# A change to a kernel

A Trainium2 kernel in raw Bass. Each change is traced through the code before it is run; then its result is given, and at the end why.

## The inputs

From the reference program:

~~~python
D_MODEL = 1024
BATCH = 1
SEQ = 1024
DEPTH = 1
MIX_WIDTH = D_MODEL
RWKV_WIDTH = MIX_WIDTH // 2
RWKV_HEAD_DIM = 64
RWKV_HEADS = RWKV_WIDTH // RWKV_HEAD_DIM
RWKV_DECAY_LORA = 64
RWKV_AAA_LORA = 64
RWKV_GATE_LORA = 128
RWKV_GN_EPS = 64e-5
GLA_WIDTH = MIX_WIDTH - RWKV_WIDTH
GLA_HEADS = 4
GLA_DV = GLA_WIDTH // GLA_HEADS
GLA_DK = GLA_DV // 2
GLA_KEY_WIDTH = GLA_HEADS * GLA_DK
GLA_GATE_LORA = 16
GLA_GATE_TEMP = 16.0
GLA_CHUNK = 64
CONV_WIDTH = 3
PLE_DIM = 256
D_FF = -(-8 * D_MODEL // (3 * 256)) * 256
NORM_EPS = 1e-6
RWKV_SPLITS = (RWKV_WIDTH, 2 * RWKV_WIDTH, 3 * RWKV_WIDTH,
               3 * RWKV_WIDTH + 2 * RWKV_DECAY_LORA,
               3 * RWKV_WIDTH + 2 * RWKV_DECAY_LORA + RWKV_AAA_LORA)
RWKV_IN_WIDTH = RWKV_SPLITS[-1] + RWKV_GATE_LORA
GLA_SPLITS = (2 * GLA_KEY_WIDTH + GLA_WIDTH, 2 * GLA_KEY_WIDTH + 2 * GLA_WIDTH)
GLA_IN_WIDTH = GLA_SPLITS[-1] + 2 * GLA_GATE_LORA
IN_WIDTH = RWKV_IN_WIDTH + GLA_IN_WIDTH
GRID_W = 64
def setup_inputs(seed=0):
    out = dict(first_inputs(seed))
    for name, value in second_inputs(seed + 1).items():
        if name != "x":
            out[name + "_2"] = value
    return out
def setup_inputs(seed=0):
    import zlib
    import numpy as np
    out = dict(_drawn_inputs(seed))
    spreads = {}
    factors = {'rwkv_ln_b': 5.857,
     'gla_a_up': 3.0,
     'ple_gate_b': 8.0,
     'ctx_2': 6.264,
     'c_ctx_2': 3.003,
     'b_ada_2': 3.407,
     'norm1_g_2': 8.0,
     'norm2_g_2': 22.074,
     'dw_bias_2': 36.919,
     'conv_ln_g_2': 51.803,
     'conv_ln_b_2': 47.371,
     'rpb_2': 25.1,
     'final_g_2': 21.769}
    for name, (base, spread) in spreads.items():
        noise = np.random.default_rng([zlib.crc32(name.encode()), seed]).standard_normal(out[name].shape)
        drawn = base * np.exp(spread * noise) if base else spread * noise
        out[name] = __import__('jax').numpy.asarray(drawn.astype(out[name].dtype))
    for name, factor in factors.items():
        out[name] = (out[name] * factor).astype(out[name].dtype)
    return out
~~~

## The kernel

This version passes the check below. Parts that the changes do not touch are left out, as marked.

~~~python
import math
from contextlib import ExitStack
import numpy as np
import concourse.bass as bass
from concourse import mybir
F32 = mybir.dt.float32
F32R = mybir.dt.float32r
ALU = mybir.AluOpType
ACTF = mybir.ActivationFunctionType
AX = mybir.AxisListType
PART = 128
TOK = 1024
# ... lines 13 to 21 left out
NSUB = 16
# ... lines 23 to 86 left out
    inv = (np.float32(10000.0) ** (-np.arange(n, dtype=f) / n)).astype(f)
    tok = np.arange(TOK)
    ch = np.arange(64)
    p = np.where((ch < 32)[:, None], (tok // GRID)[None, :], (tok % GRID)[None, :]).astype(f)
    ang = (p * inv[ch % n][:, None]).astype(f)
    sign = np.where((ch % 32) < 16, -1.0, 1.0).astype(f)[:, None]
    c["rope_cos"] = np.tile(np.cos(ang), (2, 1)).astype(f)
    c["rope_sin"] = np.tile(np.sin(ang) * sign, (2, 1)).astype(f)
    c["swap"] = (s == (q ^ 16)).astype(f)
    cs = np.clip(np.arange(GRID) - WIN_C // 2, 0, GRID - WIN_C)
    inside = (np.arange(GRID)[None, :] >= cs[:, None]) & (np.arange(GRID)[None, :] < cs[:, None] + WIN_C)
    c["col_mask"] = np.tile(np.where(inside, 0.0, NEG).astype(f), (2, 1))
    return c
class Count:
    real = False
    def __init__(self, nc, name, step):
        self.sem, self.step, self.n, self.at = nc.alloc_semaphore(name), step, 0, {}
    def one(self, *name):
        self.n += 1
        if name:
            self.at[name] = self.n
        return self.sem, self.step
    def __getitem__(self, name):
        return self, self.at[name if isinstance(name, tuple) else (name,)] if self.real else 0
    def now(self):
        return self, self.n
class Mute:
    def __getattr__(self, name):
        return self
    def __call__(self, *a, **k):
        return self
class Engine(Count):
    def __init__(self, nc, name, eng):
        super().__init__(nc, name, 1)
        self.queue, self.e, self.seen = eng, Mute(), {}
    def wait_ge(self, *marks):
        for counter, n in marks:
            if counter.real and n > self.seen.get(counter, 0):
                self.seen[counter] = n
                self.e.wait_ge(counter.sem, n * counter.step)
    @property
    def c(self):
        self.wait_ge((self, self.n))
        return self.e
def two(x):
    return x.rearrange("p (h t) -> p h t", h=2)
def half(h):
    return slice(h * HALF, (h + 1) * HALF)
def blk(n):
    return slice(n * PART, (n + 1) * PART)
def rep(ap, n):
    return ap.unsqueeze(1).to_broadcast([ap.shape[0], n] + list(ap.shape[1:]))
def rep_mid(ap, n):
    return ap.unsqueeze(2).to_broadcast([ap.shape[0], ap.shape[1], n, ap.shape[2]])
def rep_last(ap, n):
    return ap.to_broadcast([ap.shape[0], ap.shape[1], n])
H01 = [slice(0, 64), slice(64, 128)]
class Columns:
    def __init__(self):
        self.rows, self.at, self.n = [], {}, 0
    def add(self, name, ap2d):
        self.at[name] = self.n
        r = 0
        while r < ap2d.shape[0]:
            k = min(ap2d.shape[0] - r, PART - self.n % PART)
            self.rows.append((self.n, k, ap2d[r:r + k, :]))
            self.n += k
            r += k
class Kernel:
    def __init__(self, nc, ins, out):
        self.nc, self.i, self.out = nc, ins, out
        self.counters = []
        self.pe = self.engine("pe", nc.tensor)
        self.act = self.engine("act", nc.scalar)
        self.dve = self.engine("dve", nc.vector)
        self.pool = self.engine("pool", nc.gpsimd)
        self.sp = self.engine("sp", nc.sync)
        self.engines = (self.pe, self.act, self.dve, self.pool, self.sp)
        self.t_misc, self.t_h, self.t_st, self.t_in = (self.transfer(n) for n in ("t_misc", "t_h", "t_st", "t_in"))
        self.t_n, self.t_z, self.t_keep = (self.transfer(n) for n in ("t_n", "t_z", "t_keep"))
        self.t_k, self.t_r = ([self.transfer(f"{n}{k}") for k in range(8)] for n in ("t_k", "t_r"))
        self.t_b = [self.transfer(f"t_b{k}") for k in range(4)]
        self.t_lat = [self.transfer(f"t_lat{k}") for k in range(2)]
        self.t_x = [self.transfer(f"t_x{k}") for k in range(3)]
        self.t_a = [self.transfer(f"t_a{k}") for k in range(4)]
        self.t_w = [self.transfer(f"t_w{n}") for n in range(2)]
        self.t_d = [self.transfer(f"t_d{n}") for n in range(2)]
        self.t_out = [self.transfer(f"t_out{n}") for n in range(2)]
        self.ps = nc.alloc_psum_tensor("ps", [PART, 8, HALF], F32)
        self.room, self.made, self.also = 0, 0, {}
        self.dram = {}
        for n, shape in (("h", (NBLK, PART, D)), ("rows", (4, D)), ("la", (NBLK, PART, 512)), ("sg", (2, NBLK + 1, PART, RW)), ("lo", (3, PART, TOK)),
                         ("nd", (2, LANES, PART, CH)), ("zd", (2, 8, 4, 2, 2, 16, 16)), ("v", (PART, 4, TOK)), ("y_gla", (PART, 4, TOK)),
                         ("rpb", (HEADS, RPB_R, GRID, PART))):
            self.dram[n] = nc.dram_tensor(f"{n}_dram", shape, F32, kind="Internal").ap()
    def engine(self, name, queue):
        e = Engine(self.nc, name, queue)
        self.counters.append(e)
        return e
    def transfer(self, name):
        t = Count(self.nc, name, 16)
        self.counters.append(t)
        return t
    def sb(self, name, shape, dt=F32):
        n = 4
        for s in shape[1:]:
            n *= s
        self.made += 1
        t = self.nc.alloc_sbuf_tensor_at(f"{name}_{self.made}", shape, dt, offset=self.base + self.room)
        self.room += -(-n // 32) * 32
        assert self.base + self.room <= self.nc.sbuf_usable_end, (name, self.room)
        return t
    def meet(self, me, name, *more):
        me.at["end", name] = me.n
        if more:
            self.also[name] = more
        me.wait_ge(*(other["end", name] for other in self.engines), *self.also.get(name, ()))
    def col(self, name, k=0, rows=PART):
        at = self.cols_at[name] + k
        return self.cols[0:rows, at:at + 1]
    def bank2(self, j, m=PART, w=HALF):
        return self.ps[0:m, 2 * (j % 2):2 * (j % 2) + 2, 0:w]
    def setup(self, stack):
        self.plan()
    def block1(self):
        self.programs(False)
    def block2(self):
        self.programs(True)
    def programs(self, real):
        Count.real = real
        for c in self.counters:
            c.n = 0
        for e in self.engines:
            e.seen = {}
            e.e = e.queue if real else Mute()
        for program in (self.sp_program, self.pe_program, self.act_program, self.dve_program, self.pool_program):
            program()
    def plan(self):
        i, sb = self.i, self.sb
        c = Columns()
        for n in ("norm_mix_pre", "norm_mix_post", "norm_ffn_pre", "norm_ffn_post", "norm_ple", "ple_gate_b",
                  "rwkv_a0", "rwkv_k_k", "rwkv_k_a", "rwkv_ln_w", "rwkv_ln_b", "norm1_g_2", "norm2_g_2",
                  "b_ada_2", "dw_bias_2", "conv_ln_g_2", "conv_ln_b_2"):
            c.add(n, i[n].rearrange("a (n p) -> (a n) p", p=PART))
        c.add("rwkv_r_k", i["rwkv_r_k"].rearrange("a (n two) p -> (a n) (two p)", two=2))
        mu = i["rwkv_mu"]
        c.add("mu", mu[:, 0:3 * RW + PART].rearrange("a (n p) -> (a n) p", p=PART))
        c.add("mu_g", mu[:, 1728:1856])
        c.add("mu_a", mu[:, 1664:1728])
        c.add("gla_norm", i["gla_norm"])
        c.add("conv", i["gla_conv"].rearrange("a w b (n p) -> (a w b n) p", p=PART))
        c.add("dw", i["dw_kernel_2"].rearrange("a w (n p) -> (a w n) p", p=PART))
        c.add("final_g", i["final_g_2"].rearrange("(n p) -> n p", p=PART))
        c.add("c_2", i["c_2"].rearrange("a (n p) -> (a n) p", p=PART))
        c.add("c_ctx", i["c_ctx_2"].rearrange("(n p) -> n p", p=PART))
        self.columns, self.cols_at, self.nt = c, c.at, -(-c.n // PART)
        self.base = -(-self.nc.sbuf_base // 32) * 32
        self.cols = sb("cols", [PART, self.nt * PART])
        self.ident, self.ones = sb("ident", [PART, PART]), sb("ones", [PART, PART])
        self.st = sb("small", [PART, 3, 64])
        self.mod, self.gain, self.cc = sb("mod", [PART, 48, 2]), sb("gain", [PART, 3, DC]), sb("cc", [PART, DC, 2])
        self.x_y, self.eps = sb("x_y", [PART, NBLK]), sb("eps", [PART, 1])
        r0 = self.room
        self.rows = sb("rows", [PART, self.nt, PART])
        self.room = self.r0 = r0
        self.plan_block1()
        self.plan_tail()
    def plan_block1(self):
# ... lines 255 to 285 left out
        self.g_VT = sb("g_VT", [PART, NSUB, 2, PART])
# ... lines 287 to 328 left out
        self.ZZ, self.ZZ2 = [sb("s_ZZ", [PART, 4, 2, 2, CH]) for k in range(2)], sb("s_ZZ2", [PART, LANES, 2, CH])
# ... lines 330 to 336 left out
        self.VT = sb("s_VT", [PART, NSUB, 4, CH])
# ... lines 338 to 475 left out
        sp, w = self.sp, blocks[j]
# ... lines 477 to 487 left out
    def split_low(self, eng, tag, ring, blocks, j):
        n = blocks[j].shape[0] // PART * blocks[j].shape[1]
        eng.wait_ge(self.act[tag, "wh", j])
        if j >= 2:
            eng.wait_ge(self.pe[tag, j - 2])
        eng.e.tensor_tensor(ring[2][j % 2][:, 0:n], ring[0][j % 2][:, 0:n], ring[1][j % 2][:, 0:n].bitcast(F32), ALU.subtract) \
            .then_inc(*eng.one(tag, "wl", j))
# ... lines 495 to 556 left out
        sp = self.sp
# ... lines 558 to 616 left out
    def gla_in_sp(self):
        sp, i, blocks = self.sp, self.i, self.gla_blocks()
# ... lines 619 to 636 left out
        sp.e.dma_start(self.dram["rpb"].rearrange("h r q c -> (h r) q c"), rep(self.rp[:], GRID)).then_inc(*self.t_h.one("rpb"))
# ... lines 638 to 640 left out
        sp.e.dma_start(self.dram["la"].rearrange("n p c -> p n c"), self.g_la[:]).then_inc(*self.t_misc.one("la"))
# ... lines 642 to 650 left out
        after = {(j, 1): (lambda t=j - 2: decays(t)) for j in range(2, 6)}
        after[0, 1] = lambda: self.over_pe("x", NBLK, self.x_w[0][:].rearrange("p a b -> p (a b)"))
# ... lines 653 to 745 left out
    def gla_scan_sp(self):
        sp, i, la = self.sp, self.i, self.dram["la"]
# ... lines 748 to 760 left out
    def gla_chunk(u):
        return (u, NSUB - 1 - u)
# ... lines 763 to 781 left out
    def gla_scan_pe(self):
# ... lines 783 to 792 left out
        for u in range(-2, NSUB):
            n, g = u + 1, u + 2
            if g < NSUB:
                self.gla_sums_pe(g, 0)
            if 0 <= n < NSUB:
                self.gla_scores_pe(n, 0)
            if g < NSUB:
                self.gla_sums_pe(g, 1)
            if u >= 0:
# ... lines 802 to 812 left out
                for d in range(2) if u + 1 < NSUB else ():
# ... lines 814 to 818 left out
            if 0 <= n < NSUB:
# ... lines 820 to 846 left out
    def gla_scan_act(self):
# ... lines 848 to 866 left out
        for u in range(-2, NSUB):
            n, g = u + 1, u + 2
            if 0 <= u < NSUB - 1:
# ... lines 870 to 874 left out
            if g < NSUB:
                exps(g, 0)
            if 0 <= n < NSUB:
                keys(n, 0)
            if g < NSUB:
# ... lines 880 to 884 left out
            if 0 <= n < NSUB:
# ... lines 886 to 893 left out
    def gla_scan_dve(self):
# ... lines 895 to 911 left out
        for u in range(-2, NSUB):
# ... lines 913 to 915 left out
            if 0 <= n < NSUB:
                scores(n, 0)
            for d in range(2) if g < NSUB else ():
# ... lines 919 to 924 left out
            if 0 <= u < NSUB - 1:
# ... lines 926 to 928 left out
            if u >= NBLK:
                dve.wait_ge(pe["g_oo", u], act["g_o", NSUB - 1 - u])
# ... lines 931 to 977 left out
    def rwkv_in_sp(self):
        sp, blocks = self.sp, self.rwkv_blocks()
# ... lines 980 to 982 left out
        sp.e.dma_start(self.dram["y_gla"], self.g_o[:]).then_inc(*self.t_keep.one("y_gla"))
# ... lines 984 to 986 left out
        sp.e.dma_start(self.dram["lo"][0], self.r_wlo[:]).then_inc(*self.t_st.one())
        sp.e.dma_start(self.dram["lo"][1, 0:CH], self.r_alo[:]).then_inc(*self.t_st.one())
        sp.e.dma_start(self.dram["lo"][2], self.r_sglo[:]).then_inc(*self.t_st.one("lo"))
# ... lines 990 to 994 left out
        after = {(j, 1): (lambda g=g: self.ada_sum_pe(g)) for g, j in zip(range(4, 11), (3, 5, 6, 8, 10, 11, 13))}
        after[0, 1] = lambda: self.over_pe("xr", NBLK, self.r_sh[1][:])
# ... lines 997 to 1041 left out
    def rwkv_prep_sp(self):
        sp, i, sg = self.sp, self.i, self.dram["sg"]
        sp.e.dma_start(self.dram["v"], self.rkv[:, 8:12, :]).then_inc(*self.t_keep.one("v"))
        sp.wait_ge(self.dve["mod_rows"])
        sp.e.dma_start(self.dram["rows"].rearrange("r (c p) -> c r p", p=PART), self.mod_rows[:].rearrange("c (r p) -> c r p", p=PART)) \
            .then_inc(*self.t_b[0].one("rows"))
        for dst, src in ((self.r_wlo2[:], self.dram["lo"][0]), (self.r_alo2[:], self.dram["lo"][1, 0:CH]), (self.r_hsel[:], i["k_head_sel"]),
# ... lines 1049 to 1073 left out
        for c in range(4):
            pe.wait_ge(self.dve["kk_sq", c])
            self.token_sums_pe((self.r_t1, self.r_t2)[c % 2][:], self.r_hsel[:], 16 * c, NBLK, "kk_sums", c)
        for c in range(4):
            if c:
                pe.wait_ge(self.dve["kk", c - 1])
            self.over_pe("kk%d" % c, NBLK, self.r_t2)
            if c:
                pe.wait_ge(self.act["av", c - 1])
            for h in range(2):
                mm = pe.e.matmul(ps[:, h, :], self.r_aup[:, blk(c)], self.r_alo2[:, half(h)], start=True, stop=True)
            mm.then_inc(*pe.one("av", c))
        self.meet(pe, "rwkv_prep")
    def rwkv_prep_act(self):
        act = self.act
        for n in range(NBLK):
            act.wait_ge(self.dve["sg", n])
            act.e.activation(self.r_sg[:, n % 2], self.r_sg[:, n % 2], ACTF.Sigmoid).then_inc(*act.one("sg", n))
        self.rsqrt_act("kk", 64)
        for c in range(4):
            act.wait_ge(self.pe["av", c])
            if c:
                act.wait_ge(self.dve["bb", c - 1])
            act.e.activation(two(self.r_a[:]), self.ps[:, 0:2, :], ACTF.Sigmoid, bias=self.col("rwkv_a0", c)).then_inc(*act.one("av", c))
        self.meet(act, "rwkv_prep")
    def rwkv_prep_dve(self):
        dve, kb = self.dve, self.A
        dve.e.memset(self.r_wup[:], 0.0).then_inc(*dve.one("wup0"))
        dve.wait_ge(self.pe["mod_rows"])
        dve.e.tensor_copy(self.mod_rows[:], self.ps[0:DC, 5, :]).then_inc(*dve.one("mod_rows"))
        dve.wait_ge(self.t_misc["r_small"])
        for n in range(NBLK):
            b = n % 2
            dve.wait_ge(self.pe["sg", n])
            if n >= 2:
                dve.wait_ge(self.t_st["sg", n - 1])
            dve.e.tensor_tensor(self.r_sg[:, b], self.ps[:, 2 * b:2 * b + 2, :], self.r_w0[:], ALU.add).then_inc(*dve.one("sg", n))
        ka = self.cols_at["rwkv_k_a"]
        dve.e.tensor_scalar(self.r_omka[:], self.cols[:, ka:ka + 4], -1.0, 1.0, ALU.mult, ALU.add).then_inc(*dve.one())
        for c in range(4):
            kk, k, t = kb[:, c, :], self.rkv[:, 4 + c, :], (self.r_t1, self.r_t2)[c % 2]
            dve.c.tensor_scalar(kk, k, self.col("rwkv_k_k", c), None, ALU.mult).then_inc(*dve.one())
            if c >= 2:
                dve.wait_ge(self.pe["kk_sums", c - 2])
            dve.c.tensor_tensor(t[:], kk, kk, ALU.mult).then_inc(*dve.one("kk_sq", c))
        self.rsqrt_dve("kk", 64, [self.pe["kk_sums", 3]], ALU.max, 1e-24)
        for c in range(4):
            kk, bb, k = kb[:, c, :], kb[:, 4 + c, :], self.rkv[:, 4 + c, :]
            self.over_dve("kk%d" % c, self.st[:, 1, 16 * c:16 * c + 16].rearrange("p (b h) -> p b h", h=2), self.r_t2)
            dve.wait_ge(self.pe["kk%d" % c, "over"])
            dve.c.tensor_tensor(two(kk), two(kk), self.ps[:, 6:8, :], ALU.mult).then_inc(*dve.one("kk", c))
            dve.wait_ge(self.act["av", c])
            dve.c.tensor_tensor(bb, kk, self.r_a[:], ALU.mult).then_inc(*dve.one())
            dve.c.tensor_scalar(self.r_t1[:], self.r_a[:], self.col("rwkv_k_a", c), self.r_omka[:, c:c + 1], ALU.mult, ALU.add).then_inc(*dve.one("bb", c))
            dve.c.tensor_tensor(k, k, self.r_t1[:], ALU.mult).then_inc(*dve.one())
        self.meet(dve, "rwkv_prep")
    def rwkv_scan_sp(self):
        sp, i, sg, pe, dve = self.sp, self.i, self.dram["sg"], self.pe, self.dve
        for t, n in ((self.tri[:].rearrange("p a b -> p (a b)"), i["k_tri"]), (self.gram_mask[:].rearrange("p a b c -> p (a b c)"), i["k_gram_mask"]),
                     (self.lev_mask[:].rearrange("p a b c -> p (a b c)"), i["k_lev_mask"][:, 4 * 2 * CH:]), (self.eye[:], i["k_stack_eye"]),
                     (self.eye16[:].rearrange("p d b c -> p (d b c)"), i["k_eye16"])):
            sp.e.dma_start(t, n).then_inc(*self.t_misc.one("r_const"))
        self.meet(sp, "rwkv_const", self.t_misc["r_const"])
        nd, zd = self.dram["nd"], self.dram["zd"]
        sp.e.dma_start(self.sig[:], sg[:, 0].rearrange("d p c -> p d c")).then_inc(*self.t_in.one("sig", 0))
        for n in range(NSUB):
            if n % 2 == 0 and n // 2 + 1 < NBLK:
                t = n // 2 + 1
                sp.wait_ge(pe["cum", t - 1, 1])
                sp.e.dma_start(self.sig[:], sg[:, t].rearrange("d p c -> p d c")).then_inc(*self.t_in.one("sig", t))
            sp.wait_ge(dve["nm", n, 1])
            sp.e.dma_start(nd[n % 2].rearrange("l p c -> p l c"), self.NM[n % 3][:, :, 0, :]).then_inc(*self.t_n.one("out", n))
            sp.wait_ge(self.t_n["out", n])
            for k in range(8):
                for d in range(2):
                    sp.e.dma_start(self.N16[4 * k:4 * k + 4, d], nd[n % 2, 4 * d:4 * d + 4, 16 * k:16 * k + 16, 16 * (k % 4):16 * (k % 4) + 16]) \
                        .then_inc(*self.t_n.one("in", n))
            sp.wait_ge(dve["x16", n])
            sp.e.dma_start(zd[n % 2].rearrange("k x d w i c -> (k x) (d w i c)"), self.Z16[:].rearrange("p d w i c -> p (d w i c)")) \
                .then_inc(*self.t_z.one("out", n))
# ... lines 1154 to 1162 stand in the diff
    def fb(self, d, b):
        return self.ps[:, 4 * d + b, :].rearrange("p (l t) -> p l t", t=PART)
    def heads_pe(self, d, b, wide, at, terms, *name):
        pe = self.pe
        for x in range(4):
            for H in H01:
                for n, (lhsT, rhs) in enumerate(terms):
                    r, at_x = rhs(4 * d + x, H), x * wide + at
                    mm = pe.e.matmul(self.ps[H, 4 * d + b, at_x:at_x + r.shape[-1]], lhsT(4 * d + x, H), r, start=(n == 0), stop=(n == len(terms) - 1))
        mm.then_inc(*pe.one(*name))
    def cum_pe(self, t):
        pe = self.pe
        pe.wait_ge(self.t_in["sig", t])
        for d in range(2):
            for x in range(4):
                mm = pe.e.matmul(self.ps[:, 4 * d + 2 + x // 2, (x % 2) * 256:(x % 2) * 256 + 256], self.sig[:, d, blk(x)], self.tri[:, d, :],
                                 start=True, stop=True)
            mm.then_inc(*pe.one("cum", t, d))
    def rwkv_scan_pe(self):
        pe, act, dve, ps = self.pe, self.act, self.dve, self.ps
        self.meet(pe, "rwkv_const", self.t_misc["r_const"])
        for b in range(NSUB):
            for x in range(4):
                for H in H01:
                    tr = pe.e.matmul(ps[H, b // 2, (b % 2) * 256 + x * CH:(b % 2) * 256 + (x + 1) * CH], self.rkv[H, 8 + x, b * CH:(b + 1) * CH],
                                     self.eye[H, :], start=True, stop=True)
        tr.then_inc(*pe.one("VT"))
        pe.wait_ge(act["VT"])
        self.cum_pe(0)
        for u in range(-2, NSUB):
            n, m = u + 2, u + 1
            if u >= 0:
                tok = [w[0] // CH for w in self.gla_where(u // 2, u % 2)]
                S, XT, AR, BKT, MM, NM = self.S[u % 2], self.XT[u % 2], self.AR[u % 3], self.BKT[u % 3], self.MM[u % 3], self.NM[u % 3]
                v = lambda l, H: self.VT[H, tok[l // 4], l % 4, :]
                for d in range(2):
                    pe.wait_ge(dve["scaled", u, d])
                    if u % 2 == 0 and u // 2 + 1 < NBLK:
                        pe.wait_ge(act["Ei", u // 2 + 1, d])
                    elif u:
                        pe.wait_ge(act["U", u - 1, d])
                    self.heads_pe(d, 2, CH, 0, ((lambda l, H: MM[H, l, 0, :], v), (lambda l, H: AR[H, l, 0, :], lambda l, H: S[H, l, :])), "rh", u, d)
            if n < NSUB:
                AR_n = self.AR[n % 3]
                for w, name in ((0, "gb"), (1, "gk")):
                    for d in range(2):
                        pe.wait_ge(dve["pr", n, d])
                        if u >= 0:
                            pe.wait_ge(dve["xt", u, d])
                        elif u == -1:
                            pe.wait_ge(act["BKT", 0, d])
                        self.heads_pe(d, w, PART, 0, ((lambda l, H: self.BK[H, l, w, :], lambda l, H: AR_n[H, l].rearrange("p a b -> p (a b)")),), name, n, d)
            if u >= 0:
                for d in range(2):
                    pe.wait_ge(act["Rn", u, d], dve["xt", u, d])
                    self.heads_pe(d, 2, CH, 256, ((lambda l, H: XT[H, l, :], lambda l, H: self.Rn[H, l, :]),), "uu", u, d)
            if n < NSUB:
                for d in range(2):
                    pe.wait_ge(dve["nm", n, d])
                    for x in range(4):
                        for w in range(2):
                            for H in H01:
                                tr = pe.e.matmul(ps[H, 4 * d, x * PART + w * CH:x * PART + (w + 1) * CH], self.BK[H, 4 * d + x, w, :], self.eye[H, :],
                                                 start=True, stop=True)
                    tr.then_inc(*pe.one("tr", n, d))
            if u >= 0:
                for d in range(2):
                    pe.wait_ge(act["U", u, d])
                    if u:
                        pe.wait_ge(dve["y", u - 1, d])
                    self.heads_pe(d, 3, CH, 0, ((lambda l, H: BKT[H, l, 1, :], v), (lambda l, H: BKT[H, l, 0, :], lambda l, H: self.U[H, l, :])), "ss", u, d)
            if 0 <= m < NSUB:
                NM_m, ZZ, ZZ2 = self.NM[m % 3], self.ZZ[m % 2], self.ZZ2
                pe.wait_ge(self.t_z["in", m])
                for d in range(2):
                    if n < NSUB:
                        pe.wait_ge(act["BKT", n, d])
                    else:
                        pe.wait_ge(dve["xt", u, d])
                    self.heads_pe(d, 0, CH, 0, ((lambda l, H: NM_m[H, l, 0, :], lambda l, H: ZZ[H, l % 4, l // 4, 0, :]),), "p4", m, d)
            if u >= 0:
                for d in range(2):
                    pe.wait_ge(dve["S", u, d])
                    self.heads_pe(d, 3, CH, 0, ((lambda l, H: S[H, l, :], lambda l, H: AR[H, l, 1, :]), (v, lambda l, H: MM[H, l, 1, :]),
                                                (lambda l, H: self.U[H, l, :], lambda l, H: NM[H, l, 1, :])), "yy", u, d)
            if 0 <= m < NSUB:
                for d in range(2):
                    pe.wait_ge(dve["t4", m, d])
                    if n < NSUB:
                        pe.wait_ge(dve["mm", n, d])
                    for x in range(4):
                        for H in H01:
                            pe.e.matmul(ps[H, 4 * d + 1, x * PART:x * PART + CH], ZZ[H, x, d, 1, :], self.T[H, 4 * d + x, :], start=True, stop=True)
                            mm = pe.e.matmul(ps[H, 4 * d + 1, x * PART + CH:(x + 1) * PART], self.T[H, 4 * d + x, :], ZZ[H, x, d, 1, :],
                                             start=True, stop=True)
                    mm.then_inc(*pe.one("l4", m, d))
            if u % 2 and (u + 3) // 2 < NBLK:
                if u >= 0:
                    pe.wait_ge(act["U", u, 1], dve["y", u, 1])
                else:
                    pe.wait_ge(act["Ei", 0, 1])
                self.cum_pe((u + 3) // 2)
            if 0 <= m < NSUB:
                for d in range(2):
                    pe.wait_ge(dve["zz", m, d])
                    self.heads_pe(d, 0, CH, 0, ((lambda l, H: NM_m[H, l, 0, :], lambda l, H: ZZ2[H, l, 0, :]),), "p5", m, d)
                for d in range(2):
# ... lines 1270 to 1275 stand in the diff
        self.meet(act, "rwkv_const")
        act.wait_ge(pe["VT"])
        for b in range(8):
            act.e.activation(self.VT[:, 2 * b:2 * b + 2], ps[:, b, :].rearrange("p (b x c) -> p b x c", b=2, c=CH), ACTF.Copy).then_inc(*act.one("VT"))
        def exps(t):
            for d in range(2):
                cum = ps[:, 4 * d + 2:4 * d + 4, :].rearrange("p b (l x t) -> p (b l) x t", l=2, x=2)
                act.wait_ge(pe["cum", t, d])
                if t:
                    act.wait_ge(dve["pr", 2 * t - 1, d])
                act.e.activation(self.Ex[:, L[d]], cum[:, :, 1, :], ACTF.Exp).then_inc(*act.one())
                act.e.activation(self.En[:, L[d]], cum[:, :, 0, :], ACTF.Exp, scale=-1.0).then_inc(*act.one())
# ... lines 1288 to 1293 stand in the diff
                    act.e.activation(self.Rn[:, L[d]], self.hb(d, 2), ACTF.Copy, scale=-1.0).then_inc(*act.one("Rn", u, d))
                for d in range(2):
                    act.wait_ge(pe["uu", u, d])
                    act.e.activation(self.U[:, L[d]], self.hb(d, 2, 256), ACTF.Copy).then_inc(*act.one("U", u, d))
            if u + 2 < NSUB:
                for d in range(2):
                    act.wait_ge(pe["tr", u + 2, d])
                    act.e.activation(self.BKT[(u + 2) % 3][:, L[d]].rearrange("p l w c -> p l (w c)"), self.fb(d, 0), ACTF.Copy) \
                        .then_inc(*act.one("BKT", u + 2, d))
            if u % 2 and (u + 3) // 2 < NBLK:
                exps((u + 3) // 2)
        self.meet(act, "rwkv_scan")
    def rwkv_scan_pool(self):
        pool = self.pool
        for x in (self.S[0][:], self.B[:, 0:4, :], self.ZZ[0][:], self.ZZ[1][:]):
            pool.e.memset(x, 0.0).then_inc(*pool.one())
        self.meet(pool, "rwkv_const")
        self.meet(pool, "rwkv_scan")
    def substitute_dve(self, n):
        dve = self.dve
        dve.wait_ge(self.t_n["in", n])
        if n:
            dve.wait_ge(self.t_z["out", n - 1])
        dve.c.tensor_copy(self.Z16[:, :, 1], self.eye16[:]).then_inc(*dve.one())
        N, Z = self.N16[:, 0], self.Z16[:, 0, 1]
        def both(x, second, first, rest):
            return bass.AP(tensor=x.tensor, offset=x.offset + first, ap=[x.ap[0], [second - first, 2]] + rest)
        for s in range(15):
            p, q, k = 15 - s, s, 15 - s
            zn, nn = 512, 256
            part = self.tmp16[:, 0:2 * k * (s + 1)].rearrange("p (d i c) -> p d i c", d=2, i=k)
            rows = both(Z, zn + (q + 1) * 16, p, [[16, k], [1, s + 1]])
            pivot = both(Z, zn + q * 16, p * 16 + p, [[0, k], [1, s + 1]])
            col = both(N, nn + (q + 1) * 16 + q, p, [[16, k], [0, s + 1]])
            dve.c.tensor_tensor(part, col, pivot, ALU.mult).then_inc(*dve.one())
            dve.c.tensor_tensor(rows, rows, part, ALU.subtract).then_inc(*dve.one())
        dve.c.tensor_copy(self.Z16[:, :, 0], self.Z16[:, :, 1].rearrange("p d i c -> p d c i")).then_inc(*dve.one("x16", n))
    def rwkv_scan_dve(self):
        pe, act, dve, ps = self.pe, self.act, self.dve, self.ps
        L = [slice(0, 4), slice(4, 8)]
        rkv, kb = self.rkv, self.A
        dve.e.memset(self.last[:], 1.0).then_inc(*dve.one())
        self.meet(dve, "rwkv_const", self.t_misc["r_const"])
        for d in range(2):
            dve.at["scaled", 0, d] = dve.n
        def products(n):
            t, AR, F = n // 2, self.AR[n % 3], self.F[n % 3]
            where = self.gla_where(t, n % 2)
            for d in range(2):
                tok, s = where[d]
                tc, W = slice(s * CH, (s + 1) * CH), slice(tok, tok + CH)
                last = s * CH + (CH - 1 if d == 0 else 0)
                dve.wait_ge(act["Ei", t, d])
                if n >= 3:
                    dve.wait_ge(pe["yy", n - 3, d])
                if n:
                    dve.wait_ge(pe["tr", n - 1, d])
                dve.c.tensor_tensor(F[:, L[d]], self.last[:, L[d]], self.Ei[:, L[d], last:last + 1], ALU.mult).then_inc(*dve.one())
                dve.e.tensor_tensor(AR[:, L[d], 0], kb[:, 0:4, W], self.Ex[:, L[d], tc], ALU.mult).then_inc(*dve.one())
                dve.e.tensor_tensor(self.BK[:, L[d], 0], kb[:, 4:8, W], self.En[:, L[d], tc], ALU.mult).then_inc(*dve.one())
                dve.e.tensor_tensor(AR[:, L[d], 1], rkv[:, 0:4, W], self.Ei[:, L[d], tc], ALU.mult).then_inc(*dve.one())
                dve.e.tensor_tensor(self.BK[:, L[d], 1], rkv[:, 4:8, W], self.En[:, L[d], tc], ALU.mult).then_inc(*dve.one())
                dve.c.tensor_copy(self.last[:, L[d]], self.Ei[:, L[d], last:last + 1]).then_inc(*dve.one("pr", n, d))
        products(0)
        for u in range(-2, NSUB):
            n, m = u + 2, u + 1
            if n < NSUB:
                for w, to, name in ((0, self.NM[n % 3], "nm"), (1, self.MM[n % 3], "mm")):
                    for d in range(2):
                        dve.wait_ge(pe[("gb", "gk")[w], n, d])
                        dve.e.tensor_tensor(to[:, L[d]].rearrange("p l a b -> p l (a b)"), self.fb(d, w),
                                            rep(self.gram_mask[:, d].rearrange("p a b -> p (a b)"), 4), ALU.mult).then_inc(*dve.one(name, n, d))
            if u >= 0:
                S, Sn = self.S[u % 2], self.S[(u + 1) % 2]
                for d in range(2):
                    dve.wait_ge(pe["ss", u, d])
                    dve.e.tensor_tensor(Sn[:, L[d]], S[:, L[d]], self.hb(d, 3), ALU.add).then_inc(*dve.one("S", u, d))
                if m < NSUB:
                    for d in range(2):
                        dve.wait_ge(dve["S", u, d])
                        dve.e.tensor_tensor(Sn[:, L[d]], Sn[:, L[d]], rep_last(self.F[m % 3][:, L[d]], CH), ALU.mult).then_inc(*dve.one("scaled", m, d))
            if 0 <= m < NSUB:
# ... lines 1376 to 1384 left out
            if 0 <= m < NSUB:
                for d in range(2):
                    dve.wait_ge(pe["l4", m, d])
                    dve.e.tensor_tensor(self.ZZ2[:, L[d]], self.ZZ[m % 2][:, :, d],
                                        self.fb(d, 1).rearrange("p l (w c) -> p l w c", w=2), ALU.subtract).then_inc(*dve.one("zz", m, d))
# ... lines 1390 to 1395 left out
            if u + 3 < NSUB:
                products(u + 3)
            if n < NSUB:
                self.substitute_dve(n)
        self.meet(dve, "rwkv_scan")
    def rwkv_out_sp(self):
        sp, i = self.sp, self.i
        for dst, src in ((self.r_hones[:], i["k_head_ones"]), (self.r_hsel2[:], i["k_head_sel"]), (self.r_gup[:], i["rwkv_g_up"][0]),
                         (self.r_sglo2[:], self.dram["lo"][2])):
            sp.e.dma_start(dst, src).then_inc(*self.t_misc.one("ro"))
        sp.e.dma_start(self.rkv[:, 8:12, :], self.dram["v"]).then_inc(*self.t_keep.one("v_back"))
        sp.e.dma_start(self.B[:, 4:8, :], self.dram["y_gla"]).then_inc(*self.t_in.one("y_gla_back"))
# ... lines 1408 to 1416 left out
    def low_in_place(self, eng, low, x, high, *name):
        eng.e.tensor_tensor(low, x, high.bitcast(F32), ALU.subtract).then_inc(*eng.one(*name))
# ... lines 1419 to 1516 left out
    def row_sp(self, dst, src, counter, name):
        self.sp.e.dma_start(dst[:], src.to_broadcast([PART, D])).then_inc(*counter.one(name))
# ... lines 1519 to 1559 left out
        sp, i = self.sp, self.i
# ... lines 1561 to 1628 left out
        sp, pe = self.sp, self.pe
# ... lines 1630 to 1809 left out
    def ple_sp(self):
        sp, i, pe = self.sp, self.i, self.pe
# ... lines 1812 to 1820 left out
        self.row_sp(self.g5, self.dram["rows"][0:1, :], self.t_b[3], "g5")
        for t in range(NBLK):
# ... lines 1823 to 1827 left out
            sp.e.dma_start(self.dram["h"][t], self.H[:, t, :]).then_inc(*self.t_h.one("h3", t))
# ... lines 1829 to 2021 left out
    def mixers2_sp(self):
        sp, i, pe, act, dve = self.sp, self.i, self.pe, self.act, self.dve
# ... lines 2024 to 2035 left out
        for h in range(HEADS):
            src = bass.AP(tensor=self.dram["rpb"].tensor, offset=h * RPB_R * GRID * PART + GRID - 1,
# ... lines 2038 to 2074 left out
        after = {(j, 0): (lambda j=j: self.context_product_pe(j)) for j in range(12, 20)}
        after[0, 0] = lambda: self.hx_turn_pe(NBLK - 2)
        after[1, 0] = lambda: self.hx_turn_pe(NBLK - 1)
        after[1, 1] = self.context_pe
# ... lines 2079 to 2232 left out
        sp = self.sp
# ... lines 2234 to 2387 left out
    def mix2_sp(self):
        sp, i = self.sp, self.i
        self.row_sp(self.g1_row, self.dram["rows"][1:2, :], self.t_b[0], "g1_row")
        self.row_sp(self.g7, self.dram["rows"][2:3, :], self.t_b[1], "g7")
        for t in range(NBLK):
            sp.e.dma_start(self.H2[:, t, :], self.dram["h"][t]).then_inc(*self.t_r[t].one("h3", t))
# ... lines 2394 to 2485 left out
    def mlp2_sp(self):
        w1, w2 = self.i["w_mlp1_2"][0], self.i["w_mlp2_2"][0]
        def rows():
            self.row_sp(self.g2_row, self.dram["rows"][3:4, :], self.t_b[2], "g2_row")
# ... lines 2490 to 2537 left out
        sp, out = self.sp, self.out.rearrange("b (n p) c -> n p (b c)", p=PART)
# ... lines 2539 to 2560 left out
~~~

## The check

Each version is built for the chip and then run in the instruction-level simulator with its race detector on. The run must end, and the outputs must be finite and agree with the reference within bounds. A version can fail by a data race, a semaphore race, a deadlock, NaN or inf, wrong values, a read of memory that it has not written, or a refusal by the build. The simulator fills memory that was never written with NaN and refuses most reads of bytes that still belong to an earlier tile.

## Change 1, to the kernel above

~~~diff
--- before.py
+++ after.py
@@ -1154,9 +1154,7 @@
             sp.wait_ge(self.t_z["out", n])
             if n >= 2:
                 sp.wait_ge(pe["l4", n - 2, 1], dve["zz", n - 2, 1])
-            for k in range(8):
-                sp.e.dma_start(self.ZZ[n % 2][16 * k:16 * k + 16, :, :, :, 16 * (k % 4):16 * (k % 4) + 16].rearrange("i x d w c -> i (x d w) c"),
-                               zd[n % 2, k].rearrange("x d w i c -> i (x d w) c")).then_inc(*self.t_z.one("in", n))
+            self.inverse_back(sp, n, range(0, 8, 2))
         self.meet(sp, "rwkv_scan")
     def hb(self, d, b, at=0):
         return self.ps[:, 4 * d + b, at:at + 256].rearrange("p (l t) -> p l t", t=CH)
@@ -1270,6 +1268,11 @@
                     pe.wait_ge(dve["t5", m, d])
                     self.heads_pe(d, 1, CH, 0, ((lambda l, H: self.T[H, l, :], lambda l, H: ZZ2[H, l, 1, :]),), "l5", m, d)
         self.meet(pe, "rwkv_scan")
+    def inverse_back(self, eng, n, ks):
+        zd = self.dram["zd"]
+        for k in ks:
+            eng.e.dma_start(self.ZZ[n % 2][16 * k:16 * k + 16, :, :, :, 16 * (k % 4):16 * (k % 4) + 16].rearrange("i x d w c -> i (x d w) c"),
+                            zd[n % 2, k].rearrange("x d w i c -> i (x d w) c")).then_inc(*self.t_z.one("in", n))
     def rwkv_scan_act(self):
         pe, act, dve, ps = self.pe, self.act, self.dve, self.ps
         L = [slice(0, 4), slice(4, 8)]
@@ -1288,6 +1291,11 @@
                 act.e.activation(self.Ei[:, L[d]], cum[:, :, 0, :], ACTF.Exp).then_inc(*act.one("Ei", t, d))
         exps(0)
         for u in range(-2, NSUB):
+            if 0 <= u + 1 < NSUB:
+                act.wait_ge(self.t_z["out", u + 1])
+                if u >= 1:
+                    act.wait_ge(pe["l4", u - 1, 1], dve["zz", u - 1, 1])
+                self.inverse_back(act, u + 1, range(1, 8, 2))
             if u >= 0:
                 for d in range(2):
                     act.wait_ge(pe["rh", u, d])
~~~

### Trace

1. The diff, hunk by hunk.
- `rwkv_scan_sp`: the loop of eight DMAs `zd[n % 2, k]` to `self.ZZ[n % 2]` becomes `self.inverse_back(sp, n, range(0, 8, 2))`, so k = 0, 2, 4, 6. It touches DRAM `zd`, SBUF `ZZ`, counter `t_z`.
- New `inverse_back(eng, n, ks)`: the same DMA on `eng`, with `t_z.one("in", n)`.
- `rwkv_scan_act`: at the head of each trip, for u+1 in 0..15, waits on `t_z["out", u + 1]`, from u = 1 also on `pe["l4", u - 1, 1]` and `dve["zz", u - 1, 1]`, then issues k = 1, 3, 5, 7 from the scalar queue.

2. Operands and coverage. Evens and odds together give k = 0..7, and source and destination slices are unchanged. Block k fills partitions 16k..16k+15 and columns 16(k%4)..+16, so the two queues write disjoint partitions. The Trainium skill's DMA page allows plain copies from SP and ACT alike; `zd` and `ZZ` are DRAM and SBUF, both F32, with no cast. Legal. The zeros around the blocks come from the pool memsets of `ZZ[0]` and `ZZ[1]`, and ACT passes `self.meet(act, "rwkv_const")`, which waits for the pool's end mark, before its first DMA. That closes.

3. Could the new ACT waits make a cycle? At u = -1 ACT waits for `out` 0, which needs `x16` 0 from DVE trip u = -2. That trip needs `products(0)` and `products(1)`, both with t = 0 and served by `exps(0)` before the ACT loop, and the `gb`/`gk` products of PE. At general u, `out` u+1 needs `x16` u+1 at the end of DVE trip u-1, after `products(u + 2)`, which needs `Ei` for t = (u+2)//2. For u = 2 that is t = 2, made by `exps(2)` at the end of ACT trip 1. So it precedes. `l4` u-1 is issued in PE trip u-2, and `zz` u-1 in DVE trip u-2. No cycle appears among the printed lines.

4. Re-use of `ZZ`. For n = u+1, slot n%2, the earlier holder is n-2 = u-1. ACT at u = 1 handles n = 2 and waits for `l4` 0 and `zz` 0; SP at n = 2 waits for `l4` 0, `zz` 0. Both name the same marks, each with d = 1, and d = 1 follows d = 0 on its engine. The guard on the last readers of `ZZ` that are printed is carried over.

5. Now the numbers of `t_z`. `one` does `self.n += 1` and `self.at[name] = self.n` when the programs are generated, not when the DMA runs. `programs` resets `c.n = 0` and then runs `self.sp_program, self.pe_program, self.act_program, self.dve_program, self.pool_program` in that order. With no other printed use of `t_z`, the SP program before the change gives out n = 9n+1, in n = 9n+9. What does the changed one give?
SP program: n = 0: `out` is 1, four `in` calls give 2..5, so at["in", 0] = 5. n = 1: `out` 6, `in` 10. n = 7: `out` 36, `in` 40. n = 15: `out` 76, `in` 80. The rule is out 5n+1, in 5n+5.
ACT program: begins at 80, so its n = 0 sets at["in", 0] = 84, n = 1 gives 88, and n = 15 gives 144.

6. Which mark does PE get? In the real pass (`Count.real = True`) SP is generated first and rewrites at["in", m] to 5m+5; the dry pass's 84 is overwritten. PE comes next, before ACT. So `pe.wait_ge(self.t_z["in", m])` becomes: m = 0, semaphore ≥ 80; m = 1, ≥ 160; m = 15, ≥ 1280.
The true increments per n are 1 (`out`) + 4 (SP) + 4 (ACT) = 9, each of 16. For n = 0 the semaphore climbs to 144. The wait for 80 is therefore met by `out` 0 plus four increments' worth out of eight DMAs.

7. Does anything make those the four intended ones? SP and ACT both wait only for `out` 0 (mark 1, value 16) before issuing their four. The DMA page says that completion is not FIFO per issuing engine, that transfers from different issuers interleave on the same engines, and that with DMAs sharing one semaphore early engine completions of one can fill the count of another. Hence 80 can be reached by two SP and two ACT transfers, or by partial counts of all eight. PE then runs `p4` for m = 0, reading all of `ZZ[0]` partitions in both H01 halves, while other blocks may still be landing. The ACT blocks are not covered by the mark at all. `act` gives PE no order for them either, since ACT's engine counter is not incremented by these DMAs.

8. The `out` waits. For n = 1 the mark is 6, value 96. The semaphore may stand at 144 from n = 0 alone. So ACT at u = 0, after `tr` 1 and `exps(1)`, passes `act.wait_ge(self.t_z["out", 1])` without the DMA `zd[1]` having finished or even been issued: `x16` 1 comes after the fifteen steps of `substitute_dve(1)`, and ACT waits for nothing of that. The four odd DMAs would then read `zd[1]` that is not written. SP at n = 1 has issued `out` 1 itself, but its wait for 96 is also satisfied by earlier `in` increments. DVE's wait for `out` 1 before it overwrites `Z16` in `substitute_dve(2)` has the same flaw. At n = 7 the mark 36 (value 576) compares with a true value of 9·7 = 63 (1008) after n = 6: the drift grows with 4n.

9. `seen` does not help: it records the highest mark generated for each counter and only drops waits. The DVE program runs after ACT, so a DVE wait on `t_z["in", m]` would get 80+4m+4; whether the lines left out at 1376 to 1384 hold one is not shown, and nothing rests on it.

10. Weighing. Steps 2 to 4 close. Steps 5 to 8 leave one cause, two queues incrementing `t_z` while the generator numbers all SP increments before ACT's, with three effects. The earliest wait that goes wrong is PE's for `in` 0: 80 out of a possible 144, which different unordered increments can meet on every schedule. That is a semaphore race. The data race on `ZZ[0]` follows from it; the early read of `zd[1]` from ACT follows from the same numbering, through ACT's own wait for `out` 1. Expected: the detector objects to the semaphore first, with a data race as the nearest alternative.

Verdict before the run: it fails with a semaphore race (chance of passing: 2 in 100).

### Result

The version failed with a semaphore race.

~~~text
SemaphoreRace: PE (I-5142) waits for semaphore $110 t_z >= 80, which can be met by SP (I-569) (incremented it to 16), SP (I-571) (incremented it to 32), Activation (I-21814) (incremented it to 48), SP (I-572) (incremented it to 64), Activation (I-21815) (incremented it to 80) and also by SP (I-569) (incremented it to 16), SP (I-573) (incremented it to 96), Activation (I-21816) (incremented it to 112), SP (I-574) (incremented it to 128), Activation (I-21817) (incremented it to 144): on hardware the wait may pass after either.
~~~

## Trying a fix

Steps 5 to 8 found this fault: two queues increment `t_z`, numbered by one generator. PE's `t_z` >= 80 is step 6's `in` 0 mark; I-569 is `out` 0, I-571 to I-574 are SP's and I-21814 to I-21817 Activation's transfers. Activation's half needs its own counter, and PE must wait for both.

~~~diff
--- before.py
+++ after.py
@@ -164,5 +164,5 @@
         self.engines = (self.pe, self.act, self.dve, self.pool, self.sp)
         self.t_misc, self.t_h, self.t_st, self.t_in = (self.transfer(n) for n in ("t_misc", "t_h", "t_st", "t_in"))
-        self.t_n, self.t_z, self.t_keep = (self.transfer(n) for n in ("t_n", "t_z", "t_keep"))
+        self.t_n, self.t_z, self.t_za, self.t_keep = (self.transfer(n) for n in ("t_n", "t_z", "t_za", "t_keep"))
         self.t_k, self.t_r = ([self.transfer(f"{n}{k}") for k in range(8)] for n in ("t_k", "t_r"))
         self.t_b = [self.transfer(f"t_b{k}") for k in range(4)]
@@ -1155,5 +1155,5 @@
             if n >= 2:
                 sp.wait_ge(pe["l4", n - 2, 1], dve["zz", n - 2, 1])
-            self.inverse_back(sp, n, range(0, 8, 2))
+            self.inverse_back(sp, n, range(0, 8, 2), self.t_z)
         self.meet(sp, "rwkv_scan")
     def hb(self, d, b, at=0):
@@ -1232,5 +1232,5 @@
             if 0 <= m < NSUB:
                 NM_m, ZZ, ZZ2 = self.NM[m % 3], self.ZZ[m % 2], self.ZZ2
-                pe.wait_ge(self.t_z["in", m])
+                pe.wait_ge(self.t_z["in", m], self.t_za["in", m])
                 for d in range(2):
                     if n < NSUB:
@@ -1269,9 +1269,9 @@
                     self.heads_pe(d, 1, CH, 0, ((lambda l, H: self.T[H, l, :], lambda l, H: ZZ2[H, l, 1, :]),), "l5", m, d)
         self.meet(pe, "rwkv_scan")
-    def inverse_back(self, eng, n, ks):
+    def inverse_back(self, eng, n, ks, counter):
         zd = self.dram["zd"]
         for k in ks:
             eng.e.dma_start(self.ZZ[n % 2][16 * k:16 * k + 16, :, :, :, 16 * (k % 4):16 * (k % 4) + 16].rearrange("i x d w c -> i (x d w) c"),
-                            zd[n % 2, k].rearrange("x d w i c -> i (x d w) c")).then_inc(*self.t_z.one("in", n))
+                            zd[n % 2, k].rearrange("x d w i c -> i (x d w) c")).then_inc(*counter.one("in", n))
     def rwkv_scan_act(self):
         pe, act, dve, ps = self.pe, self.act, self.dve, self.ps
@@ -1296,5 +1296,5 @@
                 if u >= 1:
                     act.wait_ge(pe["l4", u - 1, 1], dve["zz", u - 1, 1])
-                self.inverse_back(act, u + 1, range(1, 8, 2))
+                self.inverse_back(act, u + 1, range(1, 8, 2), self.t_za)
             if u >= 0:
                 for d in range(2):
~~~

`t_z` then counts 5n+1 and 5n+5, all on SP, and `t_za` counts 4n+4. SP's `in` n follows its wait for `out` n, so Activation's wait stays exact. `out` n+1 follows `x16` n+1, `l4` n and PE's two waits, which also orders Activation's next transfers and the reuse of `zd`. The new risks are one more semaphore and a left-out reader of `ZZ` that does not follow `p4`; both look small. Chance of passing: 90 in 100.

The patched version passed the check.

The pass confirms that separate counters end the semaphore race and that the split over two queues builds and runs to its end; the patched version was not run on a chip. The patch cures the fault: every mark again needs all the increments it names. It keeps both halves of the change. The hunks were run only together. By the printed code, one counter could also serve if its marks were numbered 9n+1 and 9n+9, because both queues issue their `in` n transfers only after the wait for `out` n (not run).

## Why change 1 failed

The deciding rule comes from the message and the code: a wait is sound only if no uncounted increment can fill its count. Before the change SP issued all eight `in` DMAs, and mark 9 (144) for n = 0 needed every increment. The Trainium skill's DMA page adds that DMAs sharing a semaphore can fill each other's count, so on a chip `p4` could read `ZZ` blocks that have not landed (not run).

The trace in hindsight. Steps 5 to 8 decided it, and their marks and sums hold: 5, 10 and 80 for SP, 84 to 144 for ACT, and 80 against 144.

Step 8's early read of `zd[1]` and the weak wait before `Z16` is overwritten follow from the code but were not reported (not run as separate faults). The patched version has neither: its `t_z` gains 5 per n, so `out` 1 at 96 needs all six increments.

The pass also supports step 3's finding of no cycle. Step 9 leaves the unseen lines open and rests nothing on them.

To carry over. When part of a DMA group moves to a second issuing queue, recount each wait's mark against every increment that can be in flight then; a counter numbered in generation order gives wrong marks when two queues increment it in turn. Give each queue its own counter, or number the shared one so that each mark counts every increment that is not ordered after the wait or after the increments it counts.
